# A change to a kernel

A Trainium2 kernel in Tile. Each change is traced through the code before it is run; then its result is given, and at the end why.

## The inputs

From the reference program:

~~~python
D_MODEL = 1024
BATCH = 1
SEQ = 256
DEPTH = 1
HEAD_DIM = 64
N_DIFF_HEADS = D_MODEL // 2 // (2 * HEAD_DIM)
DIFF_WIDTH = N_DIFF_HEADS * 2 * HEAD_DIM
N_DIL_HEADS = D_MODEL // 2 // HEAD_DIM
DIL_WIDTH = N_DIL_HEADS * HEAD_DIM
MIX_WIDTH = DIFF_WIDTH + DIL_WIDTH
DIL_PATTERNS = ((128, 1), (512, 4), (2048, 16))
N_BUCKETS = 32
REL_MAX_DIST = 1024
Q_BLOCK = 128
N_EXPERTS = 16
EC_K = 2
D_FF = 256 * ((8 * D_MODEL // 3 + 255) // 256)
NORM_EPS = 1e-6
SUBLN_EPS = 1e-5
NEG = -1e30
DEPTH_2 = 2
GRID_W = 64
CTX_LEN = 256
N_MIXERS = 3
ROPE_THETA = 10000.0
LN_EPS = 1e-5
RMS_EPS = 1e-6
D_FF_2 = 4 * D_MODEL
MLA_HEADS = 8
MLA_Q_RANK = 512
MLA_KV_RANK = 256
MLA_NOPE = 128
MLA_ROPE = 64
MLA_V = 128
NA_HEADS = 16
NA_HEAD_DIM = D_MODEL // NA_HEADS
NA_WIN_ROWS = 8
NA_WIN_COLS = 16
GQA_HEAD_DIM = 128
GQA_Q_HEADS = D_MODEL // GQA_HEAD_DIM
GQA_KV_HEADS = GQA_Q_HEADS // 4
GQA_GROUP = GQA_Q_HEADS // GQA_KV_HEADS
_drawn_inputs = setup_inputs
def setup_inputs(seed=0):
    out = dict(first_inputs(seed))
    for name, value in second_inputs(seed + 1).items():
        if name != "x":
            out[name + "_2"] = value
    return out
def setup_inputs(seed=0):
    import zlib
    import numpy as np
    out = dict(_drawn_inputs(seed))
    spreads = {}
    factors = {'lam_q1': 3.134,
     'lam_q2': 8.0,
     'subln_g': 4.225,
     'norm2_g': 3.586,
     'norm_f_g': 2.85,
     'mla_q_norm_2': 8.0,
     'mla_kv_norm_2': 8.0,
     'na_b_qkv_2': 8.0,
     'na_rpb_2': 8.0}
    for name, (base, spread) in spreads.items():
        noise = np.random.default_rng([zlib.crc32(name.encode()), seed]).standard_normal(out[name].shape)
        drawn = base * np.exp(spread * noise) if base else spread * noise
        out[name] = __import__('jax').numpy.asarray(drawn.astype(out[name].dtype))
    for name, factor in factors.items():
        out[name] = (out[name] * factor).astype(out[name].dtype)
    return out
~~~

## The kernel

This version passes the check below. Parts that the changes do not touch are left out, as marked.

~~~python
import math
from contextlib import ExitStack
import numpy as np
import concourse.bass as bass
import concourse.tile as tile
from concourse import mybir
F32 = mybir.dt.float32
F32R = mybir.dt.float32r
AF = mybir.ActivationFunctionType
OP = mybir.AluOpType
AX = mybir.AxisListType
PSUM = bass.MemoryType.PSUM
DRAM = bass.MemoryType.DRAM
S = 256
D = 1024
NE = 16
CAP = 32
FF = 2816
FJ = FF // 4
FF2 = 4096
ALPHA = 4.0 ** 0.25
NEG = -1e30
COLS = {}
_n = 0
for _name, _w in [("norm1", 8), ("norm2", 8), ("normf", 8), ("subln", 1), ("qn", 4), ("kvn", 2),
                  ("l1g0", 8), ("l1b0", 8), ("l2g0", 8), ("l2b0", 8), ("l1g1", 8), ("l1b1", 8),
                  ("bqkv", 24), ("c", 8), ("cc", 8), ("adab", 96)]:
    COLS[_name] = (_n, _w)
    _n += _w
NCOLS = _n
TABS = {}
_n = 0
for _name, _w in [("ident", 128), ("sel", 2), ("cos", 128), ("sin", 128), ("namask", 64),
                  ("flip64", 128), ("iota", 256), ("rep", 128), ("tok", 2), ("flip", 128), ("triu", 128),
                  ("slot", 512)]:
    TABS[_name] = (_n, _w)
    _n += _w
NTABS = _n
GROUPS = [0, TABS["iota"][0], TABS["tok"][0], NTABS]
def _bucket(rel):
    n = np.abs(rel)
    nf = np.maximum(n, 1).astype(np.float32)
    large = 8 + (np.log(nf / np.float32(8)) / np.float32(math.log(128.0)) * np.float32(8)).astype(np.int32)
    large = np.minimum(large, 15)
    return np.where(rel > 0, 16, 0) + np.where(n < 8, n, large)
def shape_constants():
    d = np.arange(-255, 256)
    hot = np.zeros((32, 511), np.float32)
    hot[_bucket(d), np.arange(511)] = 1.0
    mult = (np.abs(d) <= 64).astype(int) + (d % 4 == 0) + (d % 16 == 0)
    add = np.zeros((12, 511), np.float32)
    add[4:] = np.where(mult > 0, np.log(np.maximum(mult, 1)), NEG).astype(np.float32)
    t = np.zeros((128, NTABS), np.float32)
    def put(name, v):
        o, w = TABS[name]
        t[:, o:o + w] = np.asarray(v, np.float32).reshape(128, w)
    p = np.arange(128)
    put("ident", np.eye(128))
    put("triu", p[:, None] <= p[None, :])
    put("iota", np.broadcast_to(np.arange(256), (128, 256)))
    put("slot", np.broadcast_to(np.tile(np.arange(1, 33), 16), (128, 512)))
    sel = np.zeros((128, 2))
    sel[0::32, 0] = 1
    sel[1::32, 1] = 1
    put("sel", sel)
    put("rep", p[:, None] == p[None, :] % 32)
    put("tok", np.stack([p, p + 128], 1))
    freqs = np.float32(10000.0) ** (-np.arange(16, dtype=np.float32) / np.float32(16))
    tok = np.arange(256)
    cos = np.zeros((256, 64), np.float32)
    sin = np.zeros((256, 64), np.float32)
    for b, pos in enumerate((tok // 64, tok % 64)):
        ang = pos.astype(np.float32)[:, None] * freqs[None]
        for half in range(2):
            s = slice(b * 32 + half * 16, b * 32 + half * 16 + 16)
            cos[:, s] = np.cos(ang)
            sin[:, s] = np.sin(ang) * (-1 if half == 0 else 1)
    put("cos", cos.reshape(2, 128, 64).transpose(1, 0, 2))
    put("sin", sin.reshape(2, 128, 64).transpose(1, 0, 2))
    c = np.arange(64)
    cs = np.clip(c - 8, 0, 48)
    ok = (c[None] >= cs[:, None]) & (c[None] < cs[:, None] + 16)
    put("namask", np.tile(np.where(ok, 0.0, NEG)[::-1], (2, 1)))
    put("flip", np.eye(128)[::-1])
    put("flip64", np.kron(np.eye(2), np.eye(64)[::-1]))
    return {"c_hot": hot, "c_add": add, "c_tabs": t}
MLA_PULLS = (7, 11, 15, 19)
MLP_PULLS = (10, 20, 30, 35, 40, 45)
NA_AHEAD = 2
class Loader:
    def __init__(self, bufs):
        self.free = dict(bufs)
        self.items = []
        self.next = 0
        self.tiles = {}
        self.tags = {}
        self.hold = None
    def add(self, key, tag, fn):
        self.items.append((key, tag, fn))
    def pump(self):
        while self.next < len(self.items) and self.next != self.hold:
            key, tag, fn = self.items[self.next]
            if self.free[tag] == 0:
                return
            self.free[tag] -= 1
            self.tiles[key] = fn()
            self.tags[key] = tag
            self.next += 1
    def take(self, key):
        if key not in self.tiles:
            self.pump()
        return self.tiles[key]
    def done(self, key):
        del self.tiles[key]
        self.free[self.tags[key]] += 1
        self.pump()
def pull(gen, n=1):
    for _ in range(n):
        next(gen, None)
def drain(gen):
    for _ in gen:
        pass
class Kernel:
    def __init__(self, tc, a, dbg=None):
        self.tc = tc
        self.nc = tc.nc
        self.a = a
        self.dbg = dbg or {}
        self.flip = 0
    def mm(self, out, L, R, start, stop, **kw):
        t = self.nc.tensor
        if len(L) == 1:
            t.matmul(out, L[0], R[0], start=start, stop=stop, **kw)
            return
        t.matmul(out, L[0], R[0], start=start, stop=False, **kw)
        t.matmul(out, L[0], R[1], start=False, stop=False, **kw)
        t.matmul(out, L[1], R[0], start=False, stop=stop, **kw)
    def copy(self, out, in_):
        self.flip ^= 1
        if self.flip:
            self.nc.scalar.copy(out, in_)
        else:
            self.nc.vector.tensor_copy(out, in_)
    def bank(self, tag, shape, name):
        if tag == "gu":
            return self.psp.tile([128, 2, 512], F32, name=name, tag=tag, bufs=2)
        return self.psp.tile(shape, F32, name=name, tag=tag, bufs=2)
    def s8(self, shape, name, dt=F32):
        return self.s8p.tile(shape, dt, name=name, tag="s8")
    def col(self, name, k):
        o, w = COLS[name]
        return self.cols[:, o + k:o + k + 1]
    def tab(self, name):
        o, w = TABS[name]
        g = max(i for i in range(3) if GROUPS[i] <= o)
        return self.tabs[g][:, o - GROUPS[g]:o - GROUPS[g] + w]
    def load_tabs(self, g, pool, q):
        n0, n1 = GROUPS[g:g + 2]
        self.tabs[g] = pool.tile([128, n1 - n0], F32, name="tabs%d" % g)
        q.dma_start(self.tabs[g], self.a["c_tabs"][:, n0:n1])
    def row_bcast(self, src, off, n):
        return bass.AP(tensor=src.tensor, offset=src.offset + off, ap=[[0, 128], [1, n]])
    def kp(self, w, r0, nk, c0, ncol):
        W = w.shape[-1]
        return bass.AP(tensor=w.tensor, offset=w.offset + r0 * W + c0,
                       ap=[[W, 128], [128 * W, nk], [1, ncol]])
    def debug(self, name, ap):
        if name in self.dbg:
            self.nc.sync.dma_start(self.dbg[name], ap)
    def rstd(self, out, ssq, scale, eps):
        self.nc.scalar.activation(out, ssq, AF.Sqrt, bias=self.eps[eps], scale=scale)
        self.nc.vector.reciprocal(out, out)
    def transpose_to(self, src, k0, n, tag, name, ident=None):
        p = self.bank(tag, [128, n, 256], name)
        for k in range(n):
            for tt in range(2):
                self.nc.tensor.transpose(p[:, k, tt * 128:tt * 128 + 128],
                                         src[:, tt, (k0 + k) * 128:(k0 + k + 1) * 128],
                                         self.ident if ident is None else ident)
        return p
    def run(self):
        tc, nc = self.tc, self.nc
        with ExitStack() as es:
            self.const = es.enter_context(tc.tile_pool(name="const", bufs=1))
            self.dram = es.enter_context(tc.tile_pool(name="scratch", bufs=1, space=DRAM))
            self.psp = es.enter_context(tc.tile_pool(name="ps", bufs=1, space=PSUM))
            self.s8p = es.enter_context(tc.tile_pool(name="s8", bufs=5, side="right", reuse_waits="tile"))
            self.cwp = es.enter_context(tc.tile_pool(name="cw", bufs=4, side="right", reuse_waits="tile"))
# ... lines 189 to 197 left out
    def pool(self, es, name, side=None):
        kw = {} if side is None else {"side": side}
        return es.enter_context(self.tc.tile_pool(name=name, bufs=1, reuse_waits="tile", **kw))
    def setup(self):
        nc, a, c = self.nc, self.a, self.const
        self.x = c.tile([128, 2, D], F32, name="xacc")
# ... lines 204 to 207 left out
        self.cols = c.tile([128, NCOLS], F32, name="cols")
# ... lines 209 to 211 left out
        for e in (1e-6, 1e-5):
            t = c.tile([128, 1], F32, name="eps%d" % len(self.eps))
            nc.gpsimd.memset(t, e)
            self.eps[e] = t
        self.idxg = c.tile([128, NE, 2], F32, name="idxg")
        self.mod0 = c.tile([128, 48, 2], F32, name="mod0")
        self.mod1 = c.tile([128, 48, 2], F32, name="mod1")
        self.modrow = [self.dram.tile([2, 2, 1024], F32, name="modrow%d" % i) for i in range(2)]
        self.sc32 = c.tile([128, 8, 32], F32, name="sc32")
        nc.gpsimd.memset(self.sc32, 0.0)
        self.kpc = c.tile([128, 256], F32, name="kpc")
        self.cm = {}
        for n in ("c0a", "c0m", "x0a", "x0m", "c1a", "x1a", "x1m"):
            self.cm[n] = c.tile([128, 2, 8], F32, name="cm" + n)
    def weight_loads(self):
# ... lines 227 to 230 left out
        def add(key, shape, src, q):
            def fn():
                t = self.cwp.tile([128, 2048], F32, name="cwt", tag="w", bufs=4)
                v = t[:, :shape[0] * shape[1]].rearrange("p (a b) -> p a b", a=shape[0])
                q.dma_start(v, src)
                return v
            lw.add(key, "w", fn)
            if key[0] != "c":
                self.split_order.append(key)
        def mla(who, q):
            for n in ("dkv", "dq"):
                c = a[n].shape[1]
                for i in range(2):
                    add((who, n, i), (4, c), self.kp(a[n], i * 512, 4, 0, c), q)
            for i in range(2):
                add((who, "ukv", i), (2, 1024), self.kp(a["ukv"], 0, 2, i * 1024, 1024), q)
            for i in range(4):
                add((who, "uq", i), (4, 384), self.kp(a["uq"], 0, 4, i * 384, 384), q)
            for i in range(4):
                add((who, "mwo", i), (2, 1024), self.kp(a["mla_w_o"], i * 256, 2, 0, 1024), q)
        def mlp(who, l, q):
            add((who, "w1", l, 0), (8, 256), self.kp(a["w1"][l], 0, 8, 0, 256), q)
            for c in range(16):
                if c < 15:
                    add((who, "w1", l, c + 1), (8, 256), self.kp(a["w1"][l], 0, 8, (c + 1) * 256, 256), q)
                add((who, "w2", l, c), (2, 1024), self.kp(a["w2"][l], c * 256, 2, 0, 1024), q)
# ... lines 257 to 274 left out
        self.live = 0
        self.slots = []
        lw.pump()
    def set_slots(self, pools):
        assert self.live == 0
        self.slots = list(pools)
        self.slot0 = self.nconv
    def convert(self):
# ... lines 283 to 291 left out
        for nm in ("wh", "wl"):
            x = self.slots[s].tile([128, 2048], F32R, name=nm, tag=nm + str(s), bufs=1)
# ... lines 294 to 300 left out
    def convert_ahead(self):
        while (self.live < len(self.slots) and self.nconv < len(self.split_order)
               and self.split_order[self.nconv] in self.lw.tiles):
            self.convert()
    def weight(self, key, split):
        if not split:
            return [self.lw.take(key)], lambda: self.lw.done(key)
        while key not in self.conv:
            self.convert()
        self.convert_ahead()
        def f():
            self.live -= 1
            del self.conv[key]
        return self.conv[key], f
    def ada_prepare(self):
        nc = self.nc
        for i, n in enumerate(("c", "cc")):
            o, w = COLS[n]
            nc.scalar.activation(self.sc32[:, :, i], self.cols[:, o:o + w], AF.Silu)
    def ada(self, layer, pool, nbuf, loader, q, q2):
        nc = self.nc
        W = 6144
        w = self.a["ada_w"][layer]
        for ch in range(12):
            for h in range(2):
                src = bass.AP(tensor=w.tensor, offset=w.offset + h * 512 * W + ch * 512,
                              ap=[[W, 128], [128 * W, 4], [1, 512]])
                def fn(src=src):
                    t = pool.tile([128, 4, 512], F32, name="adaw", tag="adaw", bufs=nbuf)
                    q.dma_start(t, src)
                    return t
# ... lines 332 to 337 left out
        def collect(ch, m):
# ... lines 339 to 346 left out
            if ch in (5, 11):
# ... lines 348 to 350 left out
                r = pool.tile([16, 128], F32, name="adar", tag="adar", bufs=1)
# ... lines 352 to 356 left out
        for ch in range(12):
# ... lines 358 to 366 left out
            m = pool.tile([128, 512], F32, name="adam", tag="adam", bufs=1)
# ... lines 368 to 373 left out
    def modulation(self, name, layer, kinds, who, g=None, b=None):
        nc = self.nc
        mod = (self.mod0, self.mod1)[layer]
        sh = mod[:, kinds[0] * 8:kinds[0] * 8 + 8, who]
        sc = mod[:, kinds[1] * 8:kinds[1] * 8 + 8, who]
        t = self.cm[name]
        def col(n):
            return self.cols[:, COLS[n][0]:COLS[n][0] + 8]
        if g is None:
            nc.vector.tensor_copy(t[:, 0], sc)
        else:
            nc.vector.tensor_mul(t[:, 0], sc, col(g))
        if b is None:
            nc.vector.tensor_copy(t[:, 1], sh)
        else:
            nc.vector.tensor_mul(t[:, 1], sc, col(b))
            nc.vector.tensor_add(t[:, 1], t[:, 1], sh)
    def front(self, es, right):
        tc, nc, a = self.tc, self.nc, self.a
        fw = es.enter_context(tc.tile_pool(name="fw", bufs=2))
        q = nc.gpsimd
        tbd = self.dram.tile([12, 511], F32, name="tbd")
        f1 = self.pool(es, "f1")
        rb = f1.tile([32, 12], F32, name="rb")
        lv = f1.tile([128, 4, 64], F32, name="lv")
        wr = f1.tile([128, 8, NE], F32, name="wr")
        hot = f1.tile([32, 512], F32, name="hot", tag="hot")
        addt = f1.tile([12, 512], F32, name="addt")
# ... lines 402 to 418 left out
        st = f1.tile([128, 2, 2], F32, name="st")
        warm = f1.tile([128, 2], F32, name="warm")
# ... lines 421 to 428 left out
        hT = [fwl.tile([128, 8, 256], F32R, name="hT" + n) for n in "hl"]
# ... lines 430 to 440 left out
        def load_bias(h, q):
            t = fw.tile([128, 384], F32, name="tbias", tag="tbias", bufs=NB)
            q.dma_start(t, bass.AP(tensor=tbd.tensor, offset=tbd.offset + h * 511, ap=[[1, 128], [1, 384]]))
            bias[h] = t
        NB = 6
# ... lines 446 to 450 left out
        self.rtab = self.dram.tile([16, 15, 127], F32, name="rtab")
# ... lines 452 to 456 left out
        def proj(i):
# ... lines 458 to 467 left out
            if part == 0:
                qt = fw.tile([128, 2, 256], F32, name="qtm", tag="qtm", bufs=1)
# ... lines 470 to 480 left out
        ossq = f1.tile([128, 2, 4], F32, name="ossq")
        def scores(t, qt, hs):
            w = qk[t // 8]
            t = t % 8
            sm = fw.tile([128, 2], F32, name="asum", tag="asum", bufs=4)
            mx = fw.tile([128, 2], F32, name="amx", tag="amx", bufs=4)
            e = fw.tile([128, 2, 256], F32, name="ae", tag="ae", bufs=4)
# ... lines 488 to 499 left out
        def diff_a(h, qt):
            e, r = scores(h, qt, (h, h))
            nc.vector.tensor_scalar(e[:, 0], e[:, 0], r[:, 0:1], None, op0=OP.mult)
            nc.vector.tensor_scalar(e[:, 1], e[:, 1], r[:, 1:2], nlam, op0=OP.mult, op1=OP.mult)
            nc.gpsimd.tensor_add(e[:, 0], e[:, 0], e[:, 1])
            return e
        def turn(e, n, name):
            p = self.bank("d", [128, 2, 2, 128], name)
            for j in range(n):
                for kt in range(2):
                    nc.tensor.transpose(p[:, j, kt], e[:, j, kt * 128:kt * 128 + 128], self.tab("flip"))
            pt = fw.tile([128, 2, 2, 128], F32, name="pt", tag="pt")
            self.copy(pt[:, :n], p[:, :n])
            return pt
        def diff_b(h, qt, pt):
            po = self.bank("d", [128, 128], "dpv")
            for kt in range(2):
                nc.tensor.matmul(po, pt[:, 0, kt], v[:, kt, h * 128:h * 128 + 128], start=kt == 0, stop=kt == 1)
            oo = o[:, qt, h * 128:h * 128 + 128]
            nc.vector.tensor_copy(oo, po)
            jk = fw.tile([128, 128], F32, name="jk", tag="jk")
            nc.scalar.activation(jk, oo, AF.Square, accum_out=ossq[:, qt, h:h + 1])
        def dil_a(i, qt):
            e, r = scores(8 + i, qt, (4 + 2 * i, 5 + 2 * i))
            for j in range(2):
                nc.vector.tensor_scalar(e[:, j], e[:, j], r[:, j:j + 1], None, op0=OP.mult)
            return e
        def dil_b(i, qt, pt):
            po = self.bank("d", [128, 2, 64], "dpv2")
            for j in range(2):
                for kt in range(2):
                    c0 = 512 + (2 * i + j) * 64
                    nc.tensor.matmul(po[:, j], pt[:, j, kt], v[:, kt, c0:c0 + 64], start=kt == 0, stop=kt == 1)
            c0 = 512 + 2 * i * 64
            self.copy(o[:, qt, c0:c0 + 128], po.rearrange("p a b -> p (a b)"))
# ... lines 535 to 541 left out
        le = f1.tile([128, 2], F32, name="le")
        lj = f1.tile([128, 64], F32, name="lj")
# ... lines 544 to 547 left out
        nlam = f1.tile([128, 1], F32, name="nlam")
# ... lines 549 to 552 left out
        drain(proj(4))
        fill = {0: 1, 1: 3, 2: 5, 4: 6, 5: 8, 6: 10, 8: 7, 9: 9, 10: 11}
        units = [("diff", h, qt) for h in range(4) for qt in range(2)]
        units += [("dil", i, qt) for i in range(4) for qt in range(2)]
        or_ = f1.tile([128, 2, 4], F32, name="or_")
        oT = [fwl.tile([128, 8, 256], F32R, name="oT" + n, tag="hT" + n) for n in "hl"]
        def turn_o(k):
            p = self.transpose_to(o, k, 2, "d", "trp2")
            self.put(oT, (slice(None), slice(k, k + 2)), p, self.col("subln", 0) if k < 4 else None)
        pend = []
        for n in range(len(units) + 2):
# ... lines 564 to 567 left out
            if done:
                kind, i, qt, e = done
                pt = turn(e, 1 if kind == "diff" else 2, "dt")
            g = proj(fill[n]) if n in fill else iter(())
            next(g, None)
            if n % 2 or n >= 12:
                pull(ag)
            if done:
                (diff_b if kind == "diff" else dil_b)(i, qt, pt)
# ... lines 577 to 592 left out
        py = [self.bank("gu", [128, 2, 512], "pyf") for tt in range(2)]
# ... lines 594 to 601 left out
        nm = f1.tile([128, 2], F32, name="rnm")
        aff = f1.tile([128, 2, NE], F32, name="aff")
        rs = f1.tile([128, 2], F32, name="rs")
# ... lines 605 to 639 left out
        wk = f1.tile([NE, 256], F32, name="wk", tag="hot")
        nc.vector.tensor_copy(wk, p[:NE])
        m8 = f1.tile([NE, 8], F32, name="m8")
# ... lines 643 to 649 left out
        mk = f1.tile([128, 2, NE], F32, name="mk")
        nc.vector.tensor_copy(mk, p)
        ones = f1.tile([128, 128], F32, name="ones")
# ... lines 653 to 658 left out
        sl = f1.tile([128, 2, NE], F32, name="sl")
        nc.vector.tensor_mul(sl, mk, p)
        oh = self.s8([128, 2, NE, CAP], "oh", F32R)
        slot = self.tab("slot").rearrange("p (e r) -> p e r", e=NE)
# ... lines 663 to 665 left out
        ta = self.const.tile([128, 2, NE, 2], F32, name="ta")
# ... lines 667 to 674 left out
        def slots():
            p = self.bank("d", [CAP, NE, 2], "idg")
            ohf = oh.bitcast(F32)
            for e in range(NE):
                for tt in range(2):
                    nc.tensor.matmul(p[:, e], ohf[:, tt, e], ta[:, tt, e], start=tt == 0, stop=tt == 1)
            ig = self.const.tile([CAP, NE, 2], F32, name="ig")
            nc.vector.tensor_copy(ig, p)
            p = self.bank("d", [128, NE, 2], "idg4")
            nc.tensor.matmul(p, self.tab("rep")[:CAP, :], ig, start=True, stop=True)
            nc.vector.tensor_copy(self.idxg, p)
        return xs, oh, slots
    def expert_loads(self, right):
# ... lines 688 to 691 left out
        def tile_(name):
            p = eg[le.next // 3 % 2]
            return p.tile([128, FF], F32, name=name, tag="e", bufs=3)
        def gate(n, e, k):
            def fn():
                t = tile_("wg")
                nc.sync.dma_start(t, a[n][e, k * 128:(k + 1) * 128, :])
                return t
            return fn
# ... lines 701 to 725 left out
    def experts(self, es, right, xs, oh, slots):
# ... lines 727 to 730 left out
        xeT = xp.tile([128, 8, NE * CAP], F32, name="xeT")
        def gather(k):
            p = self.bank("d", [128, 512], "gat")
            n = 0
            for tt in range(2):
                for t in xs:
                    nc.tensor.matmul(p, t[:, tt, k * 128:k * 128 + 128], oh[:, tt], start=n == 0, stop=n == 3)
                    n += 1
            if k % 2:
                nc.vector.tensor_scalar(xeT[:, k], p, self.col("norm2", k), None, op0=OP.mult)
            else:
                nc.scalar.activation(xeT[:, k], p, AF.Copy, scale=self.col("norm2", k))
# ... lines 743 to 747 left out
        for e in range(NE):
# ... lines 749 to 771 left out
            hh = ew.tile([128, 768], F32, name="hh", tag="hy")
# ... lines 773 to 776 left out
            hT = ew.tile([128, 6, 128], F32, name="hT")
# ... lines 778 to 789 left out
            sg = ew.tile([128, 256], F32, name="sg")
# ... lines 791 to 806 left out
            ye = ew.tile([128, D], F32, name="ye", tag="hy")
# ... lines 808 to 817 left out
    def put(self, op, sl, src, scale=None, bias=None):
        nc = self.nc
        if len(op) == 1:
            o = op[0][sl]
            if scale is None:
                self.copy(o, src)
            elif bias is None:
                nc.vector.tensor_scalar(o, src, scale, None, op0=OP.mult)
            else:
                nc.vector.tensor_scalar(o, src, scale, bias, op0=OP.mult, op1=OP.add)
            return
        hi, lo = op[0][sl], op[1][sl]
        assert bias is None
        if scale is not None:
            nc.scalar.activation(hi, src, AF.Copy, scale=scale)
            nc.vector.scalar_tensor_tensor(lo, src, scale, hi.bitcast(F32), op0=OP.mult, op1=OP.subtract)
        else:
            nc.scalar.copy(hi, src)
            nc.vector.tensor_sub(lo, src, hi.bitcast(F32))
    def put_steps(self, op, sl, src):
        if len(op) == 1:
            self.copy(op[0][sl], src)
            yield
            return
        self.nc.scalar.copy(op[0][sl], src)
        yield
        self.nc.vector.tensor_sub(op[1][sl], src, op[0][sl].bitcast(F32))
    def fm(self, n, split, tag, name):
        if split:
            return [self.tw.tile([128, n, 256], F32R, name=name + p, tag=tag + p, bufs=1) for p in "hl"]
        if n == 8:
            return [self.s8([128, n, 256], name)]
        return [self.sw.tile([128, n, 256], F32, name=name, tag=tag, bufs=1)]
    def modulate(self, op, src, name, tag, act=False):
        t = self.cm[name]
        for k in range(0, 8, 2):
            p = self.transpose_to(src, k, 2, tag, "mtr")
            for j in range(2):
                sc, sh = t[:, 0, k + j:k + j + 1], t[:, 1, k + j:k + j + 1]
                if act:
                    self.nc.scalar.activation(op[0][:, k + j], p[:, j], AF.Identity, bias=sh, scale=sc)
                else:
                    self.put(op, (slice(None), k + j), p[:, j], sc, sh)
            yield
    def modulate_x(self, op, x, name, tt, between=None):
# ... lines 863 to 871 left out
        def full(k, act):
            f = self.tw.tile([128, 2, 128], F32, name="full", tag="full", bufs=3)
            for j in (k, k + 1):
                sc, sh = t[:, 0, j:j + 1], t[:, 1, j:j + 1]
                if act:
                    nc.scalar.activation(f[:, j - k], p[j // 4][:, j % 4], AF.Identity, bias=sh, scale=sc)
                else:
                    nc.vector.tensor_scalar(f[:, j - k], p[j // 4][:, j % 4], sc, sh, op0=OP.mult, op1=OP.add)
            return f
        def high(k, act, f):
            h = hi[:, k:k + 2, ts]
            nc.scalar.copy(h, f) if act else nc.vector.tensor_copy(h, f)
        def low(k, eng, f):
            eng.tensor_sub(lo[:, k:k + 2, ts], f, hi[:, k:k + 2, ts].bitcast(F32))
# ... lines 886 to 900 left out
    def layer_norm(self, x, acc, g, tt):
        nc = self.nc
        st = self.rows.tile([128, 2, 6], F32, name="bst", tag="bst", bufs=2)
        mv = self.rows.tile([128, 4], F32, name="bmv", tag="bmv", bufs=2)
        y = acc[tt]
        z = x[:, tt].rearrange("p (a b) -> p a b", a=2)
        for hf in range(2):
            nc.vector.tensor_mul(y[:, hf], y[:, hf], g[:, hf * 512:hf * 512 + 512])
            nc.vector.scalar_tensor_tensor(z[:, hf], z[:, hf], ALPHA, y[:, hf], op0=OP.mult, op1=OP.add)
            nc.vector.bn_stats(st[:, hf], z[:, hf])
        nc.vector.bn_aggr(mv[:, 0:2], st)
        return mv
    def deviation(self, mv):
        self.nc.scalar.activation(mv[:, 2:3], mv[:, 1:2], AF.Sqrt, bias=self.eps[1e-5])
        self.nc.vector.reciprocal(mv[:, 2:3], mv[:, 2:3])
    def normalise(self, x, mv, tt):
        nc = self.nc
        self.deviation(mv)
        if tt == 0:
            nc.vector.scalar_tensor_tensor(mv[:, 3:4], mv[:, 0:1], -1.0, mv[:, 2:3], op0=OP.mult, op1=OP.mult)
            nc.scalar.activation(x[:, tt], x[:, tt], AF.Identity, bias=mv[:, 3:4], scale=mv[:, 2:3])
        else:
            nc.vector.tensor_scalar(x[:, tt], x[:, tt], mv[:, 0:1], mv[:, 2:3], op0=OP.subtract, op1=OP.mult)
    def rope(self, src, dst, heads, tt, rotate):
# ... lines 925 to 930 left out
        m = self.sw.tile([128, heads, 64], F32, name="ropem", tag="ropem")
# ... lines 932 to 938 left out
    def rank_norm(self, p, n, dst):
        nc = self.nc
        st = self.sw.tile([128, 2], F32, name="rnst", tag="rnst", bufs=4)
        nc.scalar.activation(dst, p, AF.Square, accum_out=st[:, 0:1])
        self.rstd(st[:, 1:2], st[:, 0:1], 1.0 / n, 1e-6)
        nc.vector.tensor_scalar(dst, p, st[:, 1:2], None, op0=OP.mult)
    def mla(self, who, hT, kT, vv, kp, split, ql, mk_oT, ebuf):
# ... lines 946 to 949 left out
        ck = sw.tile([128, 2, 256], F32, name="ck", tag="qn", bufs=2)
        kr = sw.tile([128, 2, 64], F32, name="kr", tag="kr", bufs=1)
# ... lines 952 to 975 left out
        if split:
            ckT = [sw.tile([128, 2, 256], F32R, name="ckT" + n, tag="mptS", bufs=2) for n in "hl"]
# ... lines 978 to 983 left out
        def rotated_keys():
            p = self.bank("c", [128, 256], "kpt")
            kr2 = sw.tile([128, 2, 2, 64], F32, name="kr2", tag="kr2", bufs=1)
            for tt in range(2):
                for u in range(2):
                    nc.vector.tensor_copy(kr2[:, tt, u], kr[:, tt])
                nc.tensor.transpose(p[:, tt * 128:tt * 128 + 128], kr2[:, tt].rearrange("p a b -> p (a b)"),
                                    self.ident)
            nc.scalar.copy(kp, p)
# ... lines 993 to 1027 left out
        def query_a(hp):
            wu = self.weight((w, "uq", hp), split)
            p = self.bank("d", [128, 2, 256], "pqn")
            for u in range(2):
                for kk in range(4):
                    self.mm(p[:, u], [t[:, kk, u * 192:u * 192 + 128] for t in wu[0]], [t[:, kk] for t in qlT],
                            kk == 0, kk == 3)
            qn = sw.tile([128, 2, 256], F32, name="qn", tag="qn", bufs=2)
            nc.scalar.copy(qn, p)
            qq[hp] = qn, wu
        def query_b(hp):
# ... lines 1039 to 1046 left out
            qr = sw.tile([128, 2, 2, 64], F32, name="qr", tag="qr", bufs=1)
# ... lines 1048 to 1050 left out
        def query_c(hp):
            qn, qr = qq[hp]
            p = self.bank("c", [128, 256], "qpt")
            for tt in range(2):
                nc.tensor.transpose(p[:, tt * 128:tt * 128 + 128], qr[:, tt].rearrange("p a b -> p (a b)"), self.ident)
            qp = sw.tile([128, 256], F32, name="qp", tag="qp", bufs=2)
            nc.vector.tensor_copy(qp, p)
            qq[hp] = qn, qp
        def score(n, hp, qt, qn, qp):
# ... lines 1060 to 1072 left out
            st = sw.tile([128, 4], F32, name="mst", tag="mst", bufs=4)
# ... lines 1074 to 1084 left out
        def divide(e, st):
            nc.vector.reciprocal(st[:, 2:4], st[:, 2:4])
            nc.scalar.activation(e[:, 0], e[:, 0], AF.Copy, scale=st[:, 2:3])
            nc.vector.tensor_scalar(e[:, 1], e[:, 1], st[:, 3:4], None, op0=OP.mult)
        def turn(e):
            pts = []
            for u in range(2):
# ... lines 1092 to 1094 left out
                pt = sw.tile([128, nt, 128], F32, name="mptS", tag="mptS", bufs=2)
# ... lines 1096 to 1101 left out
        def value(hp, qt, pts):
            po = self.bank("c", [128, 2, 128], "mpo")
            for u in range(2):
                h = 2 * hp + u
                for kt in range(nt):
                    nc.tensor.matmul(po[:, u], keys[kt // 2][2][:, kt % 2, h * 128:h * 128 + 128], pts[u][:, kt],
                                     start=kt == 0, stop=kt == nt - 1)
            return self.put_steps(oT, (slice(None), slice(2 * hp, 2 * hp + 2), slice(qt * 128, qt * 128 + 128)), po)
# ... lines 1110 to 1140 left out
    def resid_norm(self, x, ys, layer, which, who, g):
        nc = self.nc
        st = self.rows.tile([128, 2, 2, 6], F32, name="bst", tag="bst", bufs=1)
        mv = self.rows.tile([128, 2, 2], F32, name="bmv", tag="bmv", bufs=1)
        r = self.rows.tile([128, 2], F32, name="brs", tag="brs", bufs=1)
# ... lines 1146 to 1159 left out
    def row(self, src, off, n, bufs):
        t = self.rows.tile([128, n], F32, name="row", tag="row", bufs=bufs)
        self.nc.gpsimd.dma_start(t, self.row_bcast(src, off, n))
        return t
    def affine(self, x, gname, bname, layer, n, bufs):
        nc = self.nc
        for c0 in range(0, D, n):
            s = slice(c0, c0 + n)
            for nm, op in ((gname, OP.mult), (bname, OP.add)):
                if nm is not None:
                    t = self.row(self.a[nm], layer * D + c0, n, bufs)
                    nc.gpsimd.tensor_tensor(x[:, :, s], x[:, :, s], t[:, None, :].to_broadcast([128, 2, n]), op=op)
    def mlp(self, who, layer, hT, split, acc, first=None):
        nc = self.nc
        w = "xc"[who]
        def hidden(c):
# ... lines 1176 to 1184 left out
            u = self.sw.tile([128, 2, 256], F32, name="hu", tag="hu" if split else "qn", bufs=2)
            nc.scalar.activation(u, p, AF.Relu)
            if not split:
                h = self.sw.tile([128, 2, 256], F32, name="hs", tag="mptS", bufs=2)
# ... lines 1189 to 1191 left out
            hs = [self.sw.tile([128, 2, 256], F32R, name="hs" + n, tag="hs" + n, bufs=2) for n in "hl"]
# ... lines 1193 to 1234 left out
    def proj_out(self, keys, oT, split, ys, first=None):
        if split:
            got = {}
            for i, tts in ((0, (0, 1)), (1, (0, 1)), (2, (0,)), (3, (0,)), (2, (1,)), (3, (1,))):
                if i not in got:
                    got[i] = self.weight(keys[i], split)
                ws, f = got[i]
                for tt in tts:
                    for hf in range(2):
                        for j in range(2):
                            k = 2 * i + j
                            self.mm(ys[tt][:, hf], [t[:, k, tt * 128:tt * 128 + 128] for t in oT],
                                    [t[:, j, hf * 512:hf * 512 + 512] for t in ws], k == 0, k == 7)
                if 1 in tts:
                    f()
                elif i == 3 and first:
                    first()
                yield
            return
        ws = [self.weight(k, split) for k in keys]
        for tt in range(2):
            for hf in range(2):
                for k in range(8):
                    self.mm(ys[tt][hf](), [t[:, k, tt * 128:tt * 128 + 128] for t in oT],
                            [t[:, k % 2, hf * 512:hf * 512 + 512] for t in ws[k // 2][0]], k == 0, k == 7)
                    if k == 3:
                        yield
                if tt == 1 and hf == 1:
                    for _, f in ws:
                        f()
                yield (tt if hf == 1 else None)
    def na_proj(self, take, part, i, hT, dst, scale, tag):
# ... lines 1267 to 1280 left out
        if part == 0:
            q = self.sw.tile([128, 2, 256], F32, name="nqtm", tag="nqtm", bufs=1)
# ... lines 1283 to 1286 left out
            for j in range(2):
                nc.vector.tensor_scalar(dst[:, 2 * i + j], p[:, j], self.col("bqkv", part * 8 + 2 * i + j), scale,
                                        op0=OP.add, op1=OP.mult)
        else:
            nc.vector.tensor_tensor(dst[:, :, i * 256:i * 256 + 256], p,
                                    self.vbias[:, None, i * 256:i * 256 + 256].to_broadcast([128, 2, 256]), op=OP.add)
        yield
    def ctx_stream(self):
        nc, a = self.nc, self.a
        s8 = self.s8
        self.kTc = s8([128, 8, 256], "kTc")
        self.vc = s8([128, 2, D], "vc")
        x = s8([128, 2, D], "ctx0")
        nc.gpsimd.dma_start(x, a["ctx"].rearrange("(t p) d -> p t d", p=128))
        hT = self.fm(8, False, None, "hcT")
        yield from self.modulate(hT, x, "c0a", "c")
        oT = []
        def mk():
            oT.append(s8([128, 8, 256], "oT"))
            return oT
        eb = [self.sw.tile([128, 2, 256], F32, name="me%d" % i) for i in range(2)]
        yield from self.mla(1, hT, self.kTc, self.vc, self.kpc, False, s8([128, 2, 512], "ql"), mk,
                            lambda n: eb[n % 2])
        py = {}
        def bank(tt, hf):
            def fn():
                if (tt, hf) not in py:
                    py[tt, hf] = self.bank("c", [128, 512], "pyc")
                return py[tt, hf]
            return fn
        class Y:
            def __init__(s, tt):
                s.tt = tt
            def __getitem__(s, hf):
                return py[s.tt, hf]
        g = [self.row(self.modrow[0], (2 + 0) * 1024 + hf * 512, 512, 2) for hf in range(2)]
        rn = self.resid_norm(x, [Y(0), Y(1)], 0, 0, 1, lambda hf: g[hf])
        for tt in self.proj_out([("c", "mwo", i) for i in range(4)], oT, False,
                                [[bank(tt, hf) for hf in range(2)] for tt in range(2)]):
            if tt is not None:
                next(rn)
            yield
        drain(rn)
        hT = self.fm(8, False, None, "hcT2")
        yield from self.modulate(hT, x, "c0m", "c")
        self.affine(x, "ln1_g", "ln1_b", 0, 512, 2)
        self.debug("ca0", x)
        yield
        acc = s8([128, 2, D], "accc")
        yield from self.mlp(1, 0, hT, False, acc)
        g2 = [self.row(self.modrow[0], (2 + 1) * 1024 + hf * 512, 512, 2) for hf in range(2)]
        yield from self.resid_norm(x, [acc[:, tt].rearrange("p (a b) -> a p b", a=2) for tt in range(2)], 0, 1, 1,
                                   lambda hf: g2[hf])
        self.ctx2 = self.dram.tile([128, 2, D], F32, name="ctx2")
        nc.gpsimd.dma_start(self.ctx2, x)
        yield
    def filler(self):
        nc = self.nc
        lf = Loader({"a": 2})
        ag = self.ada(1, self.fp, 2, lf, nc.gpsimd, nc.gpsimd)
        next(ag)
        lf.pump()
        yield
        for n in range(12):
            next(ag)
            if n == 4:
                self.modulation("c1a", 1, (0, 1), 1, "l2g0", "l2b0")
                self.modulation("x1a", 1, (0, 1), 0, "l2g0", "l2b0")
                c2 = self.s8([128, 2, D], "c2")
                nc.scalar.dma_start(c2, self.ctx2)
            if n == 11:
                drain(ag)
                self.modulation("x1m", 1, (3, 4), 0, "l1g1", "l1b1")
            yield
        self.hcT = [self.fp.tile([128, 8, 256], F32R, name="hcT" + n, tag="adaw", bufs=2) for n in "hl"]
        t = self.cm["c1a"]
        for k in range(0, 8, 2):
            p = self.transpose_to(c2, k, 2, "c", "mtr")
            for j in (k, k + 1):
                f = self.tw.tile([128, 256], F32, name="fullc", tag="full", bufs=3)
                nc.scalar.activation(f, p[:, j - k], AF.Identity, bias=t[:, 1, j:j + 1], scale=t[:, 0, j:j + 1])
                nc.scalar.copy(self.hcT[0][:, j], f)
                nc.gpsimd.tensor_sub(self.hcT[1][:, j], f, self.hcT[0][:, j].bitcast(F32))
            yield
        self.kTn = self.s8([128, 8, 256], "kTn")
        self.vn = self.s8([128, 2, D], "vn")
    def na_attention(self, qT, kT, v):
        nc = self.nc
        rt = self.rtab
        W = 127
        bb = []
        bias = {}
        def new_bias(pool):
            b = pool.tile([128, 2, 14, 64], F32, name="nbias%d" % len(bb))
            nc.gpsimd.memset(b[:, :, 0:4], 0.0)
            nc.gpsimd.memset(b[:, :, 10:14], 0.0)
            bb.append(b)
            load_bias(len(bb) - 1)
        def load_bias(i):
            t = bb[i % 3]
            for s in range(2):
                for j in range(2):
                    nc.gpsimd.dma_start(t[64 * s:64 * s + 64, j, 4:10],
                                        bass.AP(tensor=rt.tensor,
                                                offset=rt.offset + (2 * i + j) * 15 * W + (5 - s) * W,
                                                ap=[[1, 64], [W, 6], [1, 64]]))
            m = self.tab("namask")
            nc.gpsimd.tensor_add(t[:, :, 4:10], t[:, :, 4:10],
                                 m[:, None, None, :].to_broadcast([128, 2, 6, 64]))
            bias[i] = t
        for i in range(2):
            new_bias(self.sw)
        oT, pool = yield
        new_bias(pool)
        def order(qt):
            a, b = (self.kTn, self.vn), (kT, v)
            return [b, a] if qt == 0 else [a, b]
        def score(i, qt):
            ps = self.bank("gu", [128, 2, 512], "nsc")
            for n, (kk, _) in enumerate(order(qt)):
                for j in range(2):
                    nc.tensor.matmul(ps[:, j, n * 256:n * 256 + 256],
                                     qT[64 * j:64 * j + 64, i, qt * 128:qt * 128 + 128],
                                     kk[64 * j:64 * j + 64, i], start=True, stop=True)
            e = pool.tile([128, 2, 512], F32, name="ne", tag="ne", bufs=2)
            st = pool.tile([128, 4], F32, name="nst", tag="nst", bufs=4)
            r0 = 6 if qt == 0 else 0
            for j in range(2):
                b = bias[i][:, j, r0:r0 + 8].rearrange("p a b -> p (a b)")
                nc.vector.tensor_tensor_reduce(e[:, j], ps[:, j], b, 1.0, -3e38, op0=OP.add, op1=OP.max,
                                               accum_out=st[:, j:j + 1])
            nc.vector.tensor_scalar(st[:, 0:2], st[:, 0:2], -1.0, None, op0=OP.mult)
            for j in range(2):
                nc.scalar.activation(e[:, j], e[:, j], AF.Exp, bias=st[:, j:j + 1], accum_out=st[:, 2 + j:3 + j])
            return e, st
        def divide(e, st):
            nc.vector.reciprocal(st[:, 2:4], st[:, 2:4])
            nc.scalar.activation(e[:, 0], e[:, 0], AF.Copy, scale=st[:, 2:3])
            nc.vector.tensor_scalar(e[:, 1], e[:, 1], st[:, 3:4], None, op0=OP.mult)
        def turn(e):
            pts = []
            for j in range(2):
# ... lines 1429 to 1431 left out
                pt = pool.tile([128, 4, 128], F32, name="npt", tag="npt", bufs=2)
# ... lines 1433 to 1438 left out
        def value(i, qt, pts):
            po = self.bank("c", [128, 128], "npo")
            for kt in range(4):
                vv = order(qt)[kt // 2][1]
                for j in range(2):
                    c0 = (2 * i + j) * 64
                    nc.tensor.matmul(po[64 * j:64 * j + 64, :], vv[:, kt % 2, c0:c0 + 64], pts[j][:, kt],
                                     start=kt == 0, stop=kt == 3, skip_group_check=True)
            return self.put_steps(oT, (slice(None), i, slice(qt * 128, qt * 128 + 128)), po)
# ... lines 1448 to 1458 left out
            if n >= 2:
                store = value(*units[n - 2], pts)
            if n % 2 and n // 2 + 3 < 8:
                load_bias(n // 2 + 3)
            yield
        drain(store)
    def tail(self, es):
        tc, nc, a = self.tc, self.nc, self.a
        self.tw = self.rows = self.pool(es, "tw")
        wa = self.pool(es, "wa", "right")
        self.set_slots([wa, wa, self.tw])
        e0 = es.enter_context(ExitStack())
        self.fp = self.pool(e0, "fp", "right")
        fill = self.filler()
        next(fill)
        x = self.x
        st = self.tw.tile([128, 2, 2], F32, name="tst", tag="tst")
        with ExitStack() as e1:
            self.sw = self.pool(e1, "mlaw")
            for tt in range(2):
                jk = self.sw.tile([128, D], F32, name="tjk", tag="tjk", bufs=1)
                nc.scalar.activation(jk, x[:, tt], AF.Square, accum_out=st[:, tt, 0:1])
                self.rstd(st[:, tt, 1:2], st[:, tt, 0:1], 1.0 / D, 1e-6)
                nc.vector.tensor_scalar(x[:, tt], x[:, tt], st[:, tt, 1:2], None, op0=OP.mult)
            hT = self.fm(8, True, "f", "hT")
            for tt in range(2):
                self.convert()
                self.modulate_x(hT, x, "x0a", tt)
            self.affine(x, "norm_f_g", None, 0, 1024, 2)
            self.debug("xf", x)
            kT, v = self.s8([128, 8, 256], "kTx"), self.s8([128, 2, D], "vx")
            kp = self.sw.tile([128, 256], F32, name="kpx", tag="kpx")
            ql = self.sw.tile([128, 2, 512], F32, name="ql", tag="tjk", bufs=1)
            eb = self.s8([128, 2, 2, 512], "meb")
            oT = []
            def mk():
                oT.extend(self.fm(8, True, "f", "oT"))
                return oT
            n = 0
            for _ in self.mla(0, hT, kT, v, kp, True, ql, mk, lambda n: eb[:, n % 2]):
                n += 1
                if n in MLA_PULLS:
                    self.ada_tag = "c" if n < 15 else "d"
                    pull(fill)
                    self.ada_tag = "c"
        def new_acc():
            return [self.bank("gu", [128, 2, 512], "accx") for tt in range(2)]
        def rows(layer, which, gn):
            return (self.row(self.modrow[layer], which * 1024, 1024, 2),
                    self.row(a[gn], layer * D, 1024, 2))
        def first(acc, rows):
            return lambda: self.normalise(x, self.layer_norm(x, acc, rows[0], 0), 0)
        def finish(acc, layer, name, rows, bn, between):
            g, gn = rows
            hT = self.fm(8, True, "f", "hTx")
            mv = self.layer_norm(x, acc, g, 1)
            bn = self.row(a[bn], layer * D, 1024, 2)
            self.modulate_x(hT, x, name, 0, lambda: self.normalise(x, mv, 1))
            between()
            self.modulate_x(hT, x, name, 1)
            for t, op in ((gn, OP.mult), (bn, OP.add)):
                nc.gpsimd.tensor_tensor(x, x, t[:, None, :].to_broadcast([128, 2, D]), op=op)
            return hT
        self.vbias = self.tw.tile([128, D], F32, name="vbias", tag="t4h", bufs=1)
        nc.gpsimd.dma_start(self.vbias, self.row_bcast(a["na_b_qkv"], 2048, D))
        acc = new_acc()
        r = rows(0, 0, "ln1_g")
        for i, _ in enumerate(self.proj_out([("x", "mwo", i) for i in range(4)], oT, True, acc, first(acc, r))):
            pull(fill, (1, 1, 2, 1, 0, 0)[i])
        hT = finish(acc, 0, "x0m", r, "ln1_b", lambda: pull(fill))
        self.debug("xa0", x)
        with ExitStack() as e1:
            self.sw = self.pool(e1, "mlpw")
            acc = new_acc()
            r = rows(0, 1, "ln2_g")
            n = 0
            for _ in self.mlp(0, 0, hT, True, acc, first(acc, r)):
                n += 1
                if n in MLP_PULLS:
                    pull(fill)
            drain(fill)
            kv = []
            def proj(part, i, x):
                if not x:
                    kv.append(self.weight(("x", "qkv", part, i), True))
                    w = kv[-1][0], lambda: None
                else:
                    w = kv.pop(0) if part else self.weight(("x", "qkv", part, i), True)
                dst = (qT, kT, v)[part] if x else (None, self.kTn, self.vn)[part]
                drain(self.na_proj(lambda p, i: w, part, i, hT if x else self.hcT, dst, (0.125, 1.0, 1.0)[part],
                                   "d" if x else "c"))
            def between():
                for i in range(NA_AHEAD):
                    proj(1, i, False)
            hT = finish(acc, 0, "x1a", r, "ln2_b", between)
            self.debug("xb0", x)
        with ExitStack() as e1:
            self.sw = self.pool(e1, "naw")
            qT, kT, v = self.s8([128, 8, 256], "qTn"), self.s8([128, 8, 256], "kTnx"), self.s8([128, 2, D], "vnx")
            att = self.na_attention(qT, kT, v)
            next(att)
            for i in range(4):
                if i + NA_AHEAD < 4:
                    proj(1, i + NA_AHEAD, False)
                proj(1, i, True)
            for i in range(4):
                proj(0, i, True)
            for i in range(4):
                proj(2, i, False)
                proj(2, i, True)
            e0.close()
            nat = self.pool(e1, "nat")
            oT = self.fm(8, True, "f", "oTn")
            att.send((oT, nat))
            drain(att)
        acc = new_acc()
        r = rows(1, 0, "ln1_g")
        drain(self.proj_out([("x", "nwo", i) for i in range(4)], oT, True, acc, first(acc, r)))
        with ExitStack() as e1:
            self.sw = self.pool(e1, "mlpw2")
            lg, lb = [self.sw.tile([128, D], F32, name="lrow%d" % i) for i in range(2)]
            nc.gpsimd.dma_start(lg, self.row_bcast(a["ln2_g"], D, D))
            nc.gpsimd.dma_start(lb, self.row_bcast(a["ln2_b"], D, D))
            hT = finish(acc, 1, "x1m", r, "ln1_b", lambda: None)
            self.debug("xa1", x)
            acc = new_acc()
            g = self.row(self.modrow[1], 1024, 1024, 2)
            def last(tt):
                mv = self.layer_norm(x, acc, g, tt)
                if tt == 0:
                    self.normalise(x, mv, 0)
                else:
                    self.deviation(mv)
                for hf in range(2):
                    s = slice(hf * 512, hf * 512 + 512)
                    if tt == 0:
                        nc.gpsimd.tensor_mul(x[:, tt, s], x[:, tt, s], lg[:, s])
# ... lines 1596 to 1605 left out
_SQUEEZE = ["w_in", "w_out", "w_router", "w_gate", "w_up", "w_down"]
# ... lines 1607 to 1632 left out
def program(nc, shapes, dbg=()):
    a = {}
    for k, v in shapes.items():
        a[k] = nc.dram_tensor("in_" + k, v.shape, mybir.dt.from_np(v.dtype), kind="ExternalInput").ap()
    a["out"] = nc.dram_tensor("out_0", (S, D), F32, kind="ExternalOutput").ap()
    d = {k: nc.dram_tensor("dbg_" + k, s, F32, kind="ExternalOutput").ap() for k, s in dbg}
    with tile.TileContext(nc) as tc:
        kn = Kernel(tc, a, d)
        kn.run()
    return kn
def kernel(**inputs):
    import concourse.bacc as bacc
    from concourse.bass_utils import run_bass_kernel_spmd
    ins = arrays(inputs)
    nc = bacc.Bacc("TRN2", target_bir_lowering=False, num_devices=1)
    program(nc, ins)
    r = run_bass_kernel_spmd(nc, [{"in_" + k: v for k, v in ins.items()}], core_ids=[0])
    return r.results[0]["out_0"][None]
~~~

## The check

Each version is built for the chip and then run in the instruction-level simulator with its race detector on. The run must end, and the outputs must be finite and agree with the reference within bounds. A version can fail by a data race, a semaphore race, a deadlock, NaN or inf, wrong values, a read of memory that it has not written, or a refusal by the build. The simulator fills memory that was never written with NaN and refuses most reads of bytes that still belong to an earlier tile. Tile gives a tile its slot at its first write; tiles of one tag take their slots in the order in which the code first writes them, while other ready work may be reordered; a deadlock over slots is found when the kernel is built.

## Change 1, to the kernel above

~~~diff
--- before.py
+++ after.py
@@ -84,8 +84,9 @@
     put("flip", np.eye(128)[::-1])
     put("flip64", np.kron(np.eye(2), np.eye(64)[::-1]))
     return {"c_hot": hot, "c_add": add, "c_tabs": t}
-MLA_PULLS = (7, 11, 15, 19)
-MLP_PULLS = (10, 20, 30, 35, 40, 45)
+MLA_PULLS = (3, 7, 11, 15, 19)
+PROJ_PULLS = (0, 0, 1, 0, 0, 0)
+MLP_PULLS = (6, 12, 18, 24, 30, 36, 42, 46, 50, 54)
 NA_AHEAD = 2
 class Loader:
     def __init__(self, bufs):
@@ -1352,6 +1353,7 @@
             if n == 4:
                 self.modulation("c1a", 1, (0, 1), 1, "l2g0", "l2b0")
                 self.modulation("x1a", 1, (0, 1), 0, "l2g0", "l2b0")
+            if n == 8:
                 c2 = self.s8([128, 2, D], "c2")
                 nc.scalar.dma_start(c2, self.ctx2)
             if n == 11:
@@ -1524,7 +1526,7 @@
         acc = new_acc()
         r = rows(0, 0, "ln1_g")
         for i, _ in enumerate(self.proj_out([("x", "mwo", i) for i in range(4)], oT, True, acc, first(acc, r))):
-            pull(fill, (1, 1, 2, 1, 0, 0)[i])
+            pull(fill, PROJ_PULLS[i])
         hT = finish(acc, 0, "x0m", r, "ln1_b", lambda: pull(fill))
         self.debug("xa0", x)
         with ExitStack() as e1:
~~~

### Trace

1. The hunks.
- Constants: `MLA_PULLS` gains step 3 (five pulls), a new `PROJ_PULLS = (0, 0, 1, 0, 0, 0)` appears, and `MLP_PULLS` goes from six to ten entries.
- `filler`: the `c2` tile (tag `s8`, 5 slots) and its load from `self.ctx2` move from `n == 4` to `n == 8`.
- `tail`: the literal tuple becomes `PROJ_PULLS[i]`. No shape, tag or pool size changes.

2. The generator is counted first. `next(fill)` stops at the first yield. Then come 12 yields (n = 0..11), then 4 yields (k = 0, 2, 4, 6), then the assignments of `kTn` and `vn`.
- Before: MLA takes n = 0..3, the projection takes 4..8 (1+1+2+1), `finish` takes 9, and MLP pulls take 10, 11 and the four k groups. `drain(fill)` ends it.
- After: MLA takes n = 0..4, the projection takes 5, `finish` takes 6, MLP pulls take 7, 8, 9, 10, 11, then four k groups, and the tenth pull ends it.
If `mlp` yields fewer than 54 times, `drain(fill)` runs the remainder before `between` reads `self.hcT` and `self.kTn`. A pull on a finished generator is harmless through `next(gen, None)`.

3. Is `PROJ_PULLS[i]` in range? The split branch of `proj_out` has six tuples and one yield each, so i = 0..5 against six entries.

4. Does n = 4, now inside MLA at step 19, claim an `s8` slot there? The live tiles are `kTc`, `vc`, `kTx`, `vx` and `meb`, all five slots. A `c2` there would be the sixth, while the remaining attention still reads the others. The moved condition `if n == 8:` puts `c2` at the second MLP pull, after MLA has ended; `kTc` and its neighbours have had their last reads. Its slot can be released without needing anything later.

5. Is `c2` written before its first read? The load is issued at n = 8, the transposes come after n = 11, and `c2` is a local set on every run through the loop. Tile orders the DMA before the transposes. `self.ctx2` was written at the end of `ctx_stream`. The later `s8` order is still c2, kTn, kTnx, qTn, vn, vnx; the sixth can use the slot of `c2` or of an earlier tile whose use is over.

6. Are the modulation inputs ready at n = 4? `modulation("c1a", 1, (0, 1), ...)` reads mod1 columns 0..15. Each chunk is 512 wide, which is four columns, so chunks 0..3 suffice. The position relative to the `ada` steps is unchanged, since n counts the same `next(ag)` calls. The bodies of `ada` and `collect` are partly left out. `cm["c1a"]` and `cm["x1a"]` are separate const tiles, and no MLA line printed uses them; MLA's input was already formed with `x0a`.

7. PSUM banks: `gu` is 2 slots of two banks, `c` and `d` two slots each, 8 banks in all. The added pull at MLA step 3 uses `ada_tag` "c". Could MLA hold both `c` slots across that yield? The step-3 region (lines 952 to 975) is left out. The pull at 7 also takes "c", which says nothing certain about 3. This stays an open, modest risk. At 15 and 19 the tag is "d", as previously.

8. The layer's row output at chunk 5 is collected around n = 5 or 6, now in the projection or in `finish`. At `between`, `modulate_x(..., 0, ...)` has been drained of its printed uses of `p`, and `x` and `mv` are not touched by the filler. `modrow[1]` is first read by `rows(1, 0, ...)`, well after the drain, through a tracked DRAM tile.

9. The MLP phase has more `ada` chunks beside `hidden`. `fp` keeps two `adaw` buffers, and `hcT` takes that tag after `drain(ag)` at n = 11, so both weight buffers have been read by then. `full` (3 slots) is used by the k groups between the two `finish` calls and every such tile is consumed within its group. The pool `fp` closes at `e0.close()`, past all uses. The bank tags of `hidden` are left out, but the same phase already ran n = 10 and 11 plus transposes with tag "c".

10. Values: chunks are computed in the same order from the same data, so only timing shifts. The riskiest new access is the `ada` bank at MLA step 3, whose neighbours are not printed. The `c2` slot, the obvious trap, is closed by `if n == 8:`. The forecast is a pass, with a slot deadlock as the residual risk.

Verdict before the run: it passes the check (chance of passing: 85 in 100).

### Result

The version passed the check.

## Why change 1 passed

A near version deadlocked:

~~~text
DeadlockException: Deadlock detected!
Tile cwt_8844 (needed by I-8845, InstDMACopy from kernel.py::236) is waiting for a slot of tag 'w' of pool 'cw' (bufs=4); all of that tag's slots are held by cwt_8127, cwt_8202, cwt_8354, cwt_8517.
Tile c2_8601 (needed by I-8602, InstDMACopy from kernel.py::1357) is waiting for a slot of tag 's8' of pool 's8' (bufs=5); all of that tag's slots are held by kTc_2007, kTx_7747, meb_7751, vc_2008, vx_7748.
Tile pqp_8636 (needed by I-8637, InstMatmult from kernel.py::136) is waiting for a slot of tag 'd' of pool 'ps' (bufs=2); all of that tag's slots are held by mpt_8603, mpt_8610.
[cut]
~~~

From that version to this one:

~~~diff
--- before.py
+++ after.py
@@ -1354,4 +1354,5 @@
                 self.modulation("c1a", 1, (0, 1), 1, "l2g0", "l2b0")
                 self.modulation("x1a", 1, (0, 1), 0, "l2g0", "l2b0")
+            if n == 8:
                 c2 = self.s8([128, 2, D], "c2")
                 nc.scalar.dma_start(c2, self.ctx2)
~~~

The place most likely to break is the `s8` pool, which has five slots. Adding step 3 to `MLA_PULLS` gives `mla` five pulls, so the pull at step 19 runs filler trip n = 4. In the near version that trip also made `c2` and its load. Its message shows the result: `c2_8601` waits for tag `s8`, whose five slots are held by `kTc`, `kTx`, `meb`, `vc` and `vx`. The attention still to come reads these tiles, so none can be released first.

The load is `nc.scalar.dma_start(c2, self.ctx2)`. Later ScalarE work, likely including the copy that empties the first of the two `mpt` banks, is placed behind it, and `pqp_8636` finds no `d` slot. That link is likely; the message lists the waits but not the copies.

`if n == 8:` moves the tile to the second MLP pull. The attention has ended there, so the old `s8` tiles can be released. In the original kernel the condition `n == 4` was safe because `mla` made only four pulls, n = 0..3, and n = 4 fell in the first projection pull. The deciding rule is that a tile needs a free slot at its first write, and here the slots are freed only by attention work that waits behind that write. It comes from the stated Tile behaviour and the message, not from a skill page.

On a chip. No chip run of this version is shown, and a pass in the simulator leaves that open.

The trace in hindsight. The forecast was right. Step 4 decided it: it put n = 4 at MLA step 19, counted the five live `s8` tiles that the near version's message names, and closed the risk with `if n == 8:`. The recount of step 2 holds: five MLA pulls, one projection pull, one in `finish` and ten in the MLP reach n = 11, the four k groups and the end. Step 7 left open whether `mla` holds both `c` banks at step 3; the pass shows that this pull builds and runs. Steps 6, 8 and 9 rest partly on left-out lines of `ada`, `collect`, `modulate_x` and `hidden`. The trace did not explain how the `c2` wait spreads to the `d` banks through the ScalarE queue.

To carry over. When more pulls of a filler generator are moved into an earlier phase, recount which trip each pull reaches, and check that every tile the trip allocates can get a slot without waiting for reads that come later in the same phase.
